# A change to a kernel

A Trainium2 kernel in raw Bass. Each change is traced through the code before it is run; then its result is given, and at the end why.

## The inputs

From the reference program:

~~~python
D_MODEL = 1024
BATCH = 1
SEQ = 256
DEPTH = 1
MEM_LEN = 256
POOL_WINDOWS = (2, 4, 8, 16)
POOL_GROUPS = 4
POOL_GROUP_DIM = D_MODEL // 8
POOL_DIM = POOL_GROUPS * POOL_GROUP_DIM
MLA_HEADS = 8
QK_NOPE_DIM = 128
QK_ROPE_DIM = 64
V_HEAD_DIM = 128
Q_LORA_RANK = 384
KV_LORA_RANK = 256
MLA_V_DIM = MLA_HEADS * V_HEAD_DIM
ROPE_THETA = 10000.0
Q_BLOCK = 128
XATTN_HEADS = 4
XATTN_HEAD_DIM = 128
XATTN_DIM = XATTN_HEADS * XATTN_HEAD_DIM
N_BRANCHES = 3
IN_SPLIT_SIZES = (POOL_DIM, Q_LORA_RANK, KV_LORA_RANK, QK_ROPE_DIM, XATTN_DIM, N_BRANCHES * D_MODEL)
D_IN = sum(IN_SPLIT_SIZES)
N_GROUPS = 4
EXPERTS_PER_GROUP = 8
N_EXPERTS = N_GROUPS * EXPERTS_PER_GROUP
TOP_K = 2
D_EXPERT = D_MODEL // 4
MOE_BLOCK = 128
RMS_EPS = 1e-6
NEG_INF = -1e30
N_HEADS = 16
HEAD_DIM = D_MODEL // N_HEADS
N_MIXERS = 2
CHUNK = 64
LEFT_CHUNKS = 8
BAND = (LEFT_CHUNKS + 1) * CHUNK
REL_CLIP = 128
N_REL = (CHUNK - 1) + REL_CLIP + 1
N_A_LAYERS = (DEPTH + N_MIXERS - 1) // N_MIXERS
def setup_inputs(seed=0):
    out = dict(first_inputs(seed))
    for name, value in second_inputs(seed + 1).items():
        if name != "x":
            out[name + "_2"] = value
    return out
def setup_inputs(seed=0):
    import zlib
    import numpy as np
    out = dict(_drawn_inputs(seed))
    spreads = {}
    factors = {'gate_b': 3.337,
     'mem_norm_g': 2.777,
     'b_router_group': 8.0,
     'b_router_expert': 2.71,
     'g_post_mix_2': 3.501,
     'g_pre_ffn_2': 3.595,
     'g_post_ffn_2': 4.84}
    for name, (base, spread) in spreads.items():
        noise = np.random.default_rng([zlib.crc32(name.encode()), seed]).standard_normal(out[name].shape)
        drawn = base * np.exp(spread * noise) if base else spread * noise
        out[name] = __import__('jax').numpy.asarray(drawn.astype(out[name].dtype))
    for name, factor in factors.items():
        out[name] = (out[name] * factor).astype(out[name].dtype)
    return out
~~~

## The kernel

This version passes the check below. Parts that the changes do not touch are left out, as marked.

~~~python
from contextlib import ExitStack
import numpy as np
import concourse.bass as bass
from concourse import mybir
F = mybir.dt.float32
FR = mybir.dt.float32r
I32 = mybir.dt.int32
ALU = mybir.AluOpType
ACT = mybir.ActivationFunctionType
AX = mybir.AxisListType.X
P = 128
RAW = 7
# ... lines 13 to 15 left out
PIECES = 4
AHEAD = 3
FILL_X = 2
# ... lines 19 to 25 stand in the diff
MAGIC = 12582912.0
ABSENT = 3.0e38
TAKEN = 2.0e38
PI_IN = 3.1415925
TWO_PI_1 = 6.28125
# ... lines 31 to 37 stand in the diff
    c[:, C_ID:C_ID + P] = np.eye(P)
    c[:, C_TRI:C_TRI + P] = np.triu(np.ones((P, P)), 1)
    c[:, C_ONE] = 1.0
    causal = np.where(np.tril(np.ones((P, P))) > 0, 0.0, NEG)
    c[:, C_MASK:C_MASK + P] = causal
    c[:, C_MASK + 2 * P:C_MASK + 3 * P] = causal
    c[:, C_IOTA:C_IOTA + CAP] = np.arange(CAP)
# ... lines 45 to 54 left out
class Points:
# ... lines 56 to 60 left out
    def up(self, name, *key):
        if name not in self.sems:
            self.sems[name] = self.semaphore("p_" + name.replace(" ", "_"))
        n = self.count[name] = self.count.get(name, 0) + 1
        assert self.real or (name, key) not in self.value, (name, key)
        self.value[name, key] = n
        self.latest = (self.sems[name], n)
        return self.sems[name], 1
    def at(self, name, *key):
        return (self.sems[name], self.value[name, key]) if self.real else (None, 1)
    def own(self):
        return self.latest
class Counting:
# ... lines 74 to 76 left out
    wait_ge = then_inc = matmul = transpose = copy = activation = tensor_copy = tensor_tensor = nothing
# ... lines 78 to 81 left out
        self.unit, self.first, self.rows, self.k0, self.last = unit, first, rows, k0, last
class Weights:
    def __init__(self):
        self.units, self.pieces, self.run, self.raws, self.key, self.total = [], [], {}, {}, {}, {}
# ... lines 86 to 98 left out
    def whole(self, key, src):
        self.raws[key], self.key[len(self.units)] = len(self.units), key
        self.units.append((src, tuple(src.shape[1:]), False))
    def plan(self):
        freed = [u for u in range(self.dense_end) if self.units[u][2]]
        self.slot, self.before, self.nth = [0] * self.dense_end, [None] * self.dense_end, []
# ... lines 105 to 124 left out
        for z, (src, _, _) in zip(self.slot, self.units):
# ... lines 126 to 132 left out
    wt = Weights()
# ... lines 134 to 148 left out
    for key, w in (("uk", w_uk), ("uv", w_uv)):
# ... lines 150 to 164 left out
    wt.dense_end, wt.dense_pieces = len(wt.units), len(wt.pieces)
    for g in range(8):
        for key, w in (("eg", w_gate_e), ("eu", w_up_e), ("ed", w_down_e)):
            for n in range(4 * g, 4 * g + 4):
                wt.whole((key, n), w[0, n].rearrange("(p k) n -> p k n", p=P))
    wt.expert_end = len(wt.units)
# ... lines 171 to 182 left out
def whole(steps):
    for _ in steps:
        pass
def beside(main, fill, n):
    for _ in main:
        for _ in range(n):
            next(fill, None)
def build(nc, x, mem, positions, w_in, gate_b, w_uq, w_uk, w_uv, pool_w, w_mem_kv, w_br_pool, w_br_mla,
          w_br_mem, w_out, w_gate_e, w_up_e, w_down_e, w_qkv, w_o, w_gate, w_up, w_down,
          gvec, grow, w_route, b_route, rel_ext, cst, cst_pool, out, force_general=False):
# ... lines 193 to 197 left out
def program(nc, ctx, x, mem, positions, gate_b, gvec, grow, w_route, b_route, rel_ext, cst, out, wt,
            w_gate_e, w_up_e, w_down_e, force_general):
    def sb(name, shape, dt=F):
        return ctx.enter_context(nc.sbuf_tensor(name, shape, dt))
    def sem(name):
        return ctx.enter_context(nc.semaphore(name))
    points = Points(sem)
    up, at, own = points.up, points.at, points.own
    bank = [ctx.enter_context(nc.psum_tensor(f"ps{i}", [P, 512], F)) for i in range(8)]
    raw = sb("raw", [P, RAW, 2048])
    with ExitStack() as rounded:
        wh, wl, fra, frb = (rounded.enter_context(nc.sbuf_tensor(n, s, FR)) for n, s in (
            ("wh", [P, PIECES, 1024]), ("wl", [P, PIECES, 1024]), ("fra", [P, 8192]), ("frb", [P, 4096])))
    ext = sb("ext", [P, EXT, 2048])
    hT = [fra[:, a:a + 2048].rearrange("p (t n) -> p t n", t=8) for a in (0, 2048)]
# ... lines 213 to 218 left out
    X = sb("X", [P, 2, 1024])
    H = sb("H", [P, 2, 1024])
    junk = sb("junk", [P, 1024])
    C = sb("C", [P, C_END])
    G = sb("G", [P, G_END])
# ... lines 224 to 228 left out
    gb = sb("gb", [P, 2, 1024])
    rt = sb("rt", [P, 640])
    flag = sb("flag", [P, 1], I32)
    S = [S3[:, i, :] for i in range(3)]
    scr = S3[:, 0:2, :].rearrange("p a n -> p (a n)")
    PT = [junk[:, 0:512], junk[:, 512:1024]]
    ident = C[:, C_ID:C_ID + P]
    half = st[:, 88:90]
    posf = st[:, 92:94]
    cosb, sinb = cs[:, 0, :, :], cs[:, 1, :, :]
    def rms(name):
        k = st[:, RMS[name]:RMS[name] + 8]
        return k[:, 0:4], k[:, 4:8]
# ... lines 242 to 273 left out
    MO = ext[:, 8, :].rearrange("p (i n) -> p i n", i=2)
    AE = [S[0][:, 0:256], S[1][:, 0:256]]
    AT = [S[0][:, 256:512], S[1][:, 256:512]]
    bias = big[:, 0:4096].rearrange("p (h n) -> p h n", h=16)
    qT = big[:, 4096:6144].rearrange("p (t n) -> p t n", t=8)
    kT = big[:, 6144:8192].rearrange("p (t n) -> p t n", t=8)
# ... lines 280 to 288 left out
    tri, ones = C[:, C_TRI:C_TRI + P], C[:, C_ONE:C_ONE + 1].to_broadcast([P, P])
# ... lines 290 to 309 left out
    s_slot = [sem(f"s_slot{z}") for z in range(RAW + EXT + BIG)]
    def landed(u):
        return s_slot[wt.slot[u]], wt.nth[u]
    def released(u):
        if wt.units[u][2]:
            return at("wl", wt.final[u])
        key = wt.key[u]
        return at("taken", key[0], key[1] // 4) if key[0] in ("eg", "eu", "ed") else at("taken", key)
    s_load = {n: sem("s_" + n) for n in ("mem0", "mem1", "gvec", "cst", "x0", "x1", "pos", "gate0", "gate1", "gffn",
                                         "gfin", "wr", "br", "pm", "pf", "bias", "out")}
    def have(name, n=1):
        return s_load[name], 16 * n
    last = {key: run[-1] for key, run in wt.run.items()}
    LATE = wt.dense_pieces
    branches = [(br, c) for br in (0, 2, 1) for c in range(2)]
# ... lines 325 to 330 stand in the diff
        return at("taken", "poolc") if g == 3 else at("pooled", g)
    def mixed_at(h):
        return at("taken", "poolw") if h == 3 else at("mixed", h)
    def sync(e, real):
        def fetch(u):
            if wt.before[u] is not None:
                e.wait_ge(*released(wt.before[u]))
# ... lines 338 to 342 left out
            else:
                e.dma_start(dst, src).then_inc(s_slot[wt.slot[u]], 16)
        def load(name, dst, src):
            e.dma_start(dst, src).then_inc(s_load[name], 16)
        def gate_bias(n):
# ... lines 348 to 352 left out
            if n == 4:
                e.wait_ge(*at("values", "m", 7))
# ... lines 355 to 422 left out
    def tensor(e, real):
        tenant = {}
        def enter(b, *freed):
            if tenant.get(b):
                e.wait_ge(*at(*tenant[b]))
            tenant[b] = freed
        def warm(n, b, src=None):
            src = C if src is None else src
            enter(b)
            for _ in range(n):
                e.matmul(bank[b][:, 0:P], src[:, 0:P], src[:, 0:P], start=True, stop=True)
        def turn(name, src, nt, banks, ready, freed="lo", only=None):
            n = 0
            for a in range(0, nt, 4) if only is None else only:
                for i in range(2):
                    k = min(4, nt - a)
                    b = banks[n]
                    n += 1
                    enter(b, freed, name, a, i)
                    for point in ready[i]:
                        e.wait_ge(*point)
                    for j in range(k):
                        t = e.transpose(bank[b][:, P * j:P * j + P], src[:, i, P * (a + j):P * (a + j) + P], ident)
                    t.then_inc(*up("turn", name, a, i))
        def two_term(o, pairs, first, final, check=True):
# ... lines 448 to 450 left out
        def tokens(key, d, y, freed, ready=(), later=()):
# ... lines 452 to 472 left out
        def features(key, b0, y, freed, ready=(), later=()):
            yh, yl = y
            m = wt.units[wt.pieces[wt.run[key][0]].unit][1][1] // P
            for q in wt.run[key]:
                p = wt.pieces[q]
                h, l = halves(q)
                for point in ready if p.k0 == 0 else later if p.k0 == 4 else ():
                    e.wait_ge(*point)
                e.wait_ge(*at("wl", q))
                for kk in range(p.rows):
                    for j in range(m):
                        k, sl = p.k0 + kk, slice(P * j, P * j + P)
                        if k == 0 and j % 2 == 0:
                            enter(b0 + j // 2, *freed, j // 2)
                        t = two_term(bank[b0 + j // 2][:, 256 * (j % 2):256 * (j % 2) + 256],
                                     ((h[:, kk, sl], yh[:, k]), (h[:, kk, sl], yl[:, k]), (l[:, kk, sl], yh[:, k])),
                                     k == 0 and j % 2 == 0, k == wt.total[key] - 1, check=False)
                t.then_inc(*up("piece", q))
                yield
# ... lines 492 to 628 left out
        for _ in range(2):
# ... lines 630 to 633 left out
        for _ in range(2):
# ... lines 635 to 662 left out
        def count():
            enter(6, "counted")
            e.matmul(bank[6][:, 64:96], ones, M[:, 0, :], start=True, stop=False)
            e.matmul(bank[6][:, 64:96], ones, M[:, 1, :], start=False, stop=True).then_inc(*up("count"))
        def gather(g):
            z = g % 2
            e.wait_ge(*at("sel", g))
            if g == 0:
                e.wait_ge(*at("h2", 1))
                e.wait_ge(*at("h2 rest"))
# ... lines 673 to 679 left out
        def gather_weights(g):
# ... lines 681 to 684 left out
            t.then_inc(*up("CM turned", g))
# ... lines 686 to 698 left out
        def experts_down(g):
            z = g % 2
            enter(1, "AT", g)
            e.wait_ge(*at("expert a", g))
# ... lines 703 to 708 stand in the diff
            for c in range(2):
                enter(2 + c, ("YE act", "YE dve")[c], g)
                for k in range(2):
# ... lines 712 to 716 left out
        def combine(g):
            for c in range(2):
                e.wait_ge(*at(("YE act", "YE dve")[c], g))
                for i in range(2):
# ... lines 721 to 724 left out
                    if g == 7:
                        t.then_inc(*up("combined", i, c))
            if g < 7:
                t.then_inc(*up("combined", g))
# ... lines 729 to 737 left out
                gather(g + 1)
            experts_down(g)
            combine(g)
# ... lines 741 to 750 stand in the diff
            yield from qk(1, 1)
            yield from qk(3, 0)
            yield from vals(1, 1)
        def r_scores(h, b):
# ... lines 755 to 760 stand in the diff
                             kT[o:o + 64, h // 2, 0:P * (i + 1)], start=True, stop=True)
            t.then_inc(*up("scores", "r", h))
        def r_values(h):
            b = (h // 2) % 2
            if h % 2 == 0:
                enter(6 + b, "finished", "r", h + 1)
            o = 64 * (h % 2)
            e.wait_ge(*at("PT", "r", h))
            causal_values(bank[6 + b][o:o + 64, 0:256], H[:, 0, 64 * h:64 * h + 64],
                          H[:, 1, 64 * h:64 * h + 64], PT[h % 2]).then_inc(*up("values", "r", h))
        def wide(q, acc, freed, y, first, final, ready):
# ... lines 772 to 774 left out
            for i in range(2):
                for c in range(2):
# ... lines 777 to 780 left out
                    t = two_term(bank[2 * c + i][:, :], ((a, wh_), (b, wh_), (a, wl_)), first, final)
                    if final and (i, c) != (1, 1):
                        t.then_inc(*up("piece", q, i, c))
            t.then_inc(*up("piece", q))
        def o_tile(k):
# ... lines 786 to 791 stand in the diff
        for step, _ in enumerate(attention("r", 16, r_scores, causal, r_values)):
            if step < 8:
                for _ in range(FILL_B[step]):
                    next(fill, None)
# ... lines 796 to 813 left out
    def general_tensor(e):
        wg, wu = (v.rearrange("p (k n) -> p k n", k=8) for v in (wg_, wu_))
        wd = wd_.rearrange("p (k n) -> p k n", k=2)
        e.wait_ge(*at("MO", 1, 1))
# ... lines 818 to 840 left out
    def scalar(e, real):
        split, limit_q = [0], [LATE]
        def split_to(n):
            while split[0] <= min(n, limit_q[0] - 1):
                q = split[0]
                p = wt.pieces[q]
# ... lines 847 to 853 stand in the diff
                split[0] += 1
        def stream(key):
            for q in wt.run[key]:
                split_to(q + AHEAD)
                yield
        def square(acc, part, scratch, *point):
            e.activation(scratch[:, 0:part.shape[-1]], part, ACT.Square, accum_out=acc).then_inc(*up("squared", *point))
        def keep(dst, b, key, *point):
            e.wait_ge(*key)
            e.copy(dst, b).then_inc(*up("kept", *point))
        def two(b):
            return bank[b][:, :].rearrange("p (j n) -> p j n", j=2)
        def high(name, dst, nt, banks, gcol, only=None):
            n = 0
            for a in range(0, nt, 4) if only is None else only:
                for i in range(2):
                    k = min(4, nt - a)
                    v = bank[banks[n]][:, 0:k * P].rearrange("p (k n) -> p k n", k=k)
                    n += 1
                    o = dst[:, a:a + k, P * i:P * i + P]
                    e.wait_ge(*at("turn", name, a, i))
                    if gcol is None:
                        t = e.copy(o, v)
                    else:
                        for j in range(k):
                            t = e.activation(o[:, j, :], v[:, j, :], ACT.Copy, scale=G[:, gcol + a + j:gcol + a + j + 1])
                    t.then_inc(*up("hi", name, a, i))
        def attention(name, heads, width, exps, finish):
            for step in range(heads + 3):
                if 0 <= step - 2 < heads:
                    h = step - 2
                    e.wait_ge(*at("turned", name, h))
                    e.copy(PT[h % 2][:, 0:width], bank[5][:, 0:width]).then_inc(*up("PT", name, h))
# ... lines 887 to 898 left out
        def x_exps(h):
            e.wait_ge(*at("maximum", "x", h))
            for i in range(2):
                t = e.activation(S[h % 3][:, 256 * i:256 * i + 256], bank[4][:, 256 * i:256 * i + 256], ACT.Exp,
                                 bias=mx(h)[:, i:i + 1], scale=float(128 ** -0.5), accum_out=sums(h)[0][:, i:i + 1])
# ... lines 904 to 929 left out
        def latents():
# ... lines 931 to 947 left out
            for i in range(2):
                for j in range(2):
                    t = e.activation(ck[0][:, j, P * i:P * i + P], bank[6][:, 256 * i + P * j:256 * i + P * j + P], ACT.Copy,
                                     scale=G[:, G_KV + j:G_KV + j + 1])
# ... lines 952 to 974 left out
        def pooling():
# ... lines 976 to 978 left out
            for g in range(5):
                if g < 4:
                    keep(pT[:, g, :], bank[4 + g % 2][:, 0:256], pooled(g), "pT", g)
                if g:
# ... lines 983 to 985 left out
                    e.copy(yp[0][:, h, :], gts[0][h % 2][:, 0:256]).then_inc(*up("yp hi", h))
        def gate(n):
            yield from stream(("gate", *branches[n]))
            for i, g in enumerate(gts[n // 5]):
                e.wait_ge(*at("biased", n, i))
                e.activation(g, g, ACT.Tanh, scale=0.5).then_inc(*up("tanh", n, i))
# ... lines 992 to 1008 left out
        for _ in range(2):
# ... lines 1010 to 1013 left out
        for _ in range(2):
# ... lines 1015 to 1018 left out
        for c in range(2):
            for i in range(2):
                e.wait_ge(*at("x1", c, i))
                if (c, i) != (0, 0):
                    e.wait_ge(*own())
                square(rms("h2")[0][:, 2 * c + i:2 * c + i + 1], X[:, i, 512 * c:512 * c + 512], junk[:, 0:512], "h2", c, i)
# ... lines 1025 to 1031 stand in the diff
        e.wait_ge(*at("group maximum"))
        for i in range(2):
            t = e.activation(E4[:, i, :], gl[:, i, :], ACT.Exp, bias=ng[:, i, :], accum_out=gs[:, i, :])
        e.wait_ge(*at("expert maximum"))
        for i in range(2):
            t = e.activation(E32[:, i, :], EM[:, i, :], ACT.Exp, bias=nm[:, i, :])
        t.then_inc(*up("route exp"))
        def gather(g):
            e.wait_ge(*at("gathered", g, 0))
            e.copy(XE[g % 2][:, 0:4, :], bank[2][:, :].rearrange("p (j n) -> p j n", j=4)).then_inc(*up("XE act", g))
        gather(0)
        for g in range(8):
# ... lines 1044 to 1049 left out
            e.wait_ge(*at("CM turned", g))
            e.copy(CM[z], bank[1][:, 0:256]).then_inc(*up("CM", g))
            if g < 7:
                gather(g + 1)
            e.wait_ge(*at("AT turned", g))
            e.copy(AT[z], bank[1][:, 0:256]).then_inc(*up("AT", g))
            e.wait_ge(*at("down", g))
            e.copy(YE[0], bank[2][:, :]).then_inc(*up("YE act", g))
        if real:
# ... lines 1059 to 1081 stand in the diff
            yield from vals(1, 1)
        def r_finish(h):
            if h % 2:
# ... lines 1085 to 1091 stand in the diff
        for step, _ in enumerate(attention("r", 16, 384, causal_exps("r"), r_finish)):
            if step < 8:
                for _ in range(FILL_B[step]):
                    next(fill, None)
# ... lines 1096 to 1101 left out
        for i in range(2):
            for c in range(2):
                e.wait_ge(*(at("piece", q_o) if (i, c) == (1, 1) else at("piece", q_o, i, c)))
# ... lines 1105 to 1113 left out
        for c in range(12):
            z = c % 2
            if c < 11:
                whole(stream(("fg", c)))
                e.wait_ge(*at("piece", last["fg", c]))
                if c:
                    e.wait_ge(*at("al", c - 1))
                e.activation(S[0], bank[4 + 2 * z][:, :], ACT.Silu).then_inc(*up("silu", c, 0))
                whole(stream(("fu", c)))
                e.wait_ge(*at("a", c, 0))
                e.copy(ah[z].rearrange("p k n -> p (k n)"), S[1]).then_inc(*up("ah", c))
# ... lines 1125 to 1127 left out
        for i in range(2):
            for c in range(2):
                e.wait_ge(*(at("piece", q_f) if (i, c) == (1, 1) else at("piece", q_f, i, c)))
                e.wait_ge(*(at("squared", "ffn", 1) if (i, c) == (0, 0) else own()))
# ... lines 1132 to 1142 left out
    def vector(e, real):
        split, limit_q = [0], [LATE]
        def split_to(n):
            while split[0] <= min(n, limit_q[0] - 1):
                q = split[0]
                h, l = halves(q)
                e.wait_ge(*at("wh", q))
                e.tensor_tensor(l, piece_view(q), h.bitcast(F), ALU.subtract).then_inc(*up("wl", q))
                split[0] += 1
        def stream(key):
            for q in wt.run[key]:
                split_to(q + AHEAD)
                yield
        def square(acc, part, *point):
# ... lines 1157 to 1163 stand in the diff
            n = 0
            for a in range(0, nt, 4) if only is None else only:
                for i in range(2):
                    k = min(4, nt - a)
                    v = bank[banks[n]][:, 0:k * P].rearrange("p (k n) -> p k n", k=k)
                    n += 1
                    h, l = (d[:, a:a + k, P * i:P * i + P] for d in dst)
                    e.wait_ge(*at("hi", name, a, i))
                    if gcol is None:
                        t = e.tensor_tensor(l, v, h.bitcast(F), ALU.subtract)
                    else:
                        for j in range(k):
                            t = e.scalar_tensor_tensor(l[:, j, :], v[:, j, :], G[:, gcol + a + j:gcol + a + j + 1],
                                                       h[:, j, :].bitcast(F), ALU.mult, ALU.subtract)
                    t.then_inc(*up("lo", name, a, i))
# ... lines 1179 to 1218 left out
        e.wait_ge(*have("mem1"))
# ... lines 1220 to 1225 left out
        e.wait_ge(*have("x1"))
        e.wait_ge(*at("squared dve", "mem"))
        square(rms("x")[0][:, 1:2], X[:, 1, :], "x")
        e.wait_ge(*at("turn", "mem", 4, 1))
        for i in range(2):
            scaled("x", H, X, i)
        e.wait_ge(*have("pos"))
        e.wait_ge(*have("cst"))
# ... lines 1234 to 1238 left out
        for f, shift in ((0, 0.25), (1, 0.0)):
            o = cs[:, f, :, :]
            e.wait_ge(*own())
            e.tensor_scalar(fr[1], fr[0], float(1 / (2 * np.pi)), shift, ALU.mult, ALU.add).then_inc(*up("angle", f, "turns"))
            for c in (MAGIC, -MAGIC):
                e.wait_ge(*own())
                e.tensor_scalar(fr[1], fr[1], c, None, ALU.add).then_inc(*up("angle", f, c))
            for n, c in enumerate((TWO_PI_1, TWO_PI_2, TWO_PI_3)):
                e.wait_ge(*own())
                e.scalar_tensor_tensor(o, fr[1], -c, fr[0] if n == 0 else o, ALU.mult, ALU.add).then_inc(*up("angle", f, n))
            if f == 0:
                e.wait_ge(*own())
                e.tensor_scalar(o, o, float(np.pi / 2), None, ALU.add).then_inc(*up("angle", f, "cosine"))
            e.wait_ge(*own())
            e.tensor_scalar(o, o, PI_IN, -PI_IN, ALU.min, ALU.max).then_inc(*(up("angles") if f else up("angle", f, "in")))
        whole(stream(("mkv", 1)))
        low("x", hT, 8, (4, 5, 6, 7), G_MIX)
        whole(stream("xq"))
# ... lines 1257 to 1263 stand in the diff
            yield from stream("kvd")
# ... lines 1265 to 1271 stand in the diff
                e.tensor_scalar(lat2[:, i, :], src[:, 0:256], rms("kv")[1][:, i:i + 1], None, ALU.mult)
                x1, x2, ct, sn = src[:, 256:288], src[:, 288:320], cosb[:, i, :], sinb[:, i, :]
                e.tensor_tensor(tm[:, 0:32], x1, ct, ALU.mult)
# ... lines 1275 to 1283 left out
            e.wait_ge(*at("hi", "lat2", 0, 1))
            for i in range(2):
# ... lines 1286 to 1289 left out
                t.then_inc(*up("lo", "lat2", 0, i))
            e.memset(krT[0][64:128, :], 0.0)
            e.memset(krT[1][0:64, :], 0.0)
            e.wait_ge(*at("kr turned"))
# ... lines 1294 to 1297 left out
            for i in range(2):
# ... lines 1299 to 1304 left out
                e.wait_ge(*(at("piece", last["uqr"], 0) if i == 0 else at("piece", last["uqr"])))
# ... lines 1306 to 1373 left out
        for _ in range(2):
# ... lines 1375 to 1378 left out
        for _ in range(2):
# ... lines 1380 to 1383 left out
        def first_residual(c, i):
            xs = X[:, i, 512 * c:512 * c + 512]
            e.wait_ge(*(at("piece", last["out", c], 0) if i == 0 else at("piece", last["out", c])))
            e.tensor_tensor(xs, xs, bank[(2, 0)[c] + i][:, :], ALU.add).then_inc(*up("x1", c, i))
        def turned_residual(a, i):
            e.wait_ge(*at("turn", "x1", a, i))
            e.tensor_copy(x1T[:, a:a + 4, P * i:P * i + P],
                          bank[4 + a // 2 + i][:, :].rearrange("p (j n) -> p j n", j=4)).then_inc(*up("x1T", "x1", a, i))
        def gains(c, i):
            k8 = slice(64 * c, 64 * c + 64)
            e.tensor_tensor(H[:, i, :].rearrange("p (k c) -> p k c", k=8)[:, :, k8],
                            X[:, i, :].rearrange("p (c k) -> p k c", k=8)[:, :, k8],
                            gb[:, 0, :].rearrange("p (c k) -> p k c", k=8)[:, :, k8], ALU.mult).then_inc(*up("h2 gains", c, i))
        for i in range(2):
            first_residual(0, i)
        e.wait_ge(*have("wr"))
        e.tensor_tensor(wr, wr, G[:, G_ROUTE:G_ROUTE + 8].unsqueeze(2).to_broadcast([P, 8, 36]), ALU.mult).then_inc(
# ... lines 1401 to 1404 left out
        e.wait_ge(*have("gffn"))
# ... lines 1406 to 1410 left out
        gains(1, 0)
        first_residual(1, 1)
        for i in range(2):
            turned_residual(4, i)
        n_route = [0]
        def routed():
# ... lines 1417 to 1423 stand in the diff
                *up("L", i))
        e.wait_ge(*own())
        e.tensor_reduce(g1, gl, AX, ALU.max).then_inc(*routed())
# ... lines 1427 to 1456 left out
        e.tensor_scalar(PX, M, -1000.0, 1000.0, ALU.mult, ALU.add).then_inc(*routed())
        e.scalar_tensor_tensor(H[:, 1, :].rearrange("p (k c) -> p k c", k=8)[:, :, 64:128],
                               X[:, 1, :].rearrange("p (c k) -> p k c", k=8)[:, :, 64:128], rms("h2")[1][:, 1:2],
                               gb[:, 0, :].rearrange("p (c k) -> p k c", k=8)[:, :, 64:128], ALU.mult,
                               ALU.mult).then_inc(*up("h2 rest"))
# ... lines 1462 to 1479 left out
        def select(g):
            z = g % 2
            s = [sel[z][:, a:a + 128].rearrange("p (e s) -> p e s", e=4) for a in (0, 128, 256, 384)]
            if g > 1:
                e.wait_ge(*at("CM turned", g - 2))
# ... lines 1485 to 1503 left out
        for g in range(8):
# ... lines 1505 to 1511 left out
            e.tensor_tensor(AE[z], AE[z], bank[0][:, 256:512], ALU.mult).then_inc(*up("expert a", g))
            if g < 7:
# ... lines 1514 to 1552 stand in the diff
            if h % 2:
                k = h // 2
# ... lines 1555 to 1562 stand in the diff
            if step < 8:
                for _ in range(FILL_B[step]):
                    next(fill, None)
            if step == 7:
                whole(fill)
            if step in TILE_AT:
                k = TILE_AT[step]
                split_to(wt.run["o", k // 2][k % 2] + AHEAD)
# ... lines 1571 to 1577 stand in the diff
                    t.then_inc(*up("normed " + name, i, c))
                e.wait_ge(*own())
                e.tensor_tensor(X[:, i, :], X[:, i, :], H[:, i, :], ALU.add).then_inc(*up("added", name, i))
        add_normed("o", 0, have("pm"))
        for i in range(2):
            scaled("ffn", H, X, i)
        split_to(wt.run["o", 3][1] + AHEAD)
        low("ffn", hT, 8, (4, 5, 6, 7), G_FFN2)
        for c in range(12):
            z = c % 2
            if c < 11:
                whole(stream(("fg", c)))
                whole(stream(("fu", c)))
                e.wait_ge(*at("piece", last["fu", c]))
# ... lines 1592 to 1594 left out
                e.tensor_tensor(S[1], S[0], bank[5 + 2 * z][:, :], ALU.mult).then_inc(*up("a", c, 0))
                e.wait_ge(*at("ah", c))
                e.tensor_tensor(al[z].rearrange("p k n -> p (k n)"), S[1], ah[z].rearrange("p k n -> p (k n)").bitcast(F),
                                ALU.subtract).then_inc(*up("al", c))
# ... lines 1599 to 1601 left out
    def general_vector(e):
        e.wait_ge(*at("YE act", 7))
        e.wait_ge(*at("MO", 1, 1))
        e.tensor_copy(WC, W).then_inc(f_end, 1)
        e.wait_ge(f_end, 1)
        e.tensor_copy(MO, X[:, :, :]).then_inc(f_end, 1)
        e.wait_ge(f_end, 2)
        e.sem_clear(f_end)
        with e.Fori(0, 32):
# ... lines 1611 to 1616 left out
            for i in range(2):
                for c in range(2):
                    o = MO[:, i, 512 * c:512 * c + 512]
                    e.scalar_tensor_tensor(o, bank[2 + 2 * i + c][:, :], WC[:, i, 0:1], o, ALU.mult,
                                           ALU.add).then_inc(f_end, 1)
# ... lines 1622 to 1628 left out
    def gpsimd(e, real):
        def root(name, i, width, n=1, more=False):
            ss, r = rms(name)
            if more:
                e.tensor_tensor(ss[:, i:i + n], ss[:, i:i + n], ss[:, i + 2:i + 2 + n], ALU.add).then_inc(*up("sum", name, i))
                e.wait_ge(*own())
# ... lines 1635 to 1643 stand in the diff
            root(name, 0, 1024)
            e.wait_ge(*at("squared dve", name))
            root(name, 1, 1024)
        for name, width in (("q", 384), ("kv", 256)):
            e.wait_ge(*at("squared", name, 1))
# ... lines 1649 to 1661 stand in the diff
            e.wait_ge(*at("squared", "o", i, 1))
            root("o", i, 1024, more=True)
        for i in range(2):
            e.wait_ge(*at("squared", "ffn", i))
            root("ffn", i, 1024)
        for i in range(2):
            e.wait_ge(*at("squared", "out", i, 1))
# ... lines 1669 to 1674 left out
    block = ctx.enter_context(nc.Block())
    @block.sync
    def _(e):
# ... lines 1678 to 1680 left out
    def _(e):
# ... lines 1682 to 1684 left out
    def _(e):
# ... lines 1686 to 1688 left out
    def _(e):
# ... lines 1690 to 1692 left out
    def _(e):
        points.begin()
        gpsimd(e, True)
def kernel(**inputs):
# ... lines 1697 to 1706 left out
    rel_ext = np.stack([rel_ext[:, 127 - p:383 - p] for p in range(P)])
    route = np.concatenate([a["w_router_group"][0], a["w_router_expert"][0]], axis=1)
    arrays = {
        "x": a["x"], "mem": a["mem"], "positions": np.ascontiguousarray(a["positions"].reshape(2, P).T),
        "w_in": a["w_in"], "gate_b": a["gate_b"], "w_uq": a["w_uq"], "w_uk": a["w_uk"], "w_uv": a["w_uv"],
        "pool_w": a["pool_w"], "w_mem_kv": a["w_mem_kv"], "w_br_pool": a["w_br_pool"], "w_br_mla": a["w_br_mla"],
        "w_br_mem": a["w_br_mem"], "w_out": a["w_out"], "w_gate_e": a["w_gate_e"], "w_up_e": a["w_up_e"],
# ... lines 1714 to 1720 stand in the diff
        "b_route": np.ascontiguousarray(np.concatenate([a["b_router_group"], a["b_router_expert"]], axis=1)),
        "rel_ext": np.ascontiguousarray(rel_ext), "cst": c, "cst_pool": pool,
    }
# ... lines 1724 to 1730 left out
~~~

## The check

Each version is built for the chip and then run in the instruction-level simulator with its race detector on. The run must end, and the outputs must be finite and agree with the reference within bounds. A version can fail by a data race, a semaphore race, a deadlock, NaN or inf, wrong values, a read of memory that it has not written, or a refusal by the build. The simulator fills memory that was never written with NaN and refuses most reads of bytes that still belong to an earlier tile. The race detector takes semaphore waits and drains, with what follows from them, as order. Queue order serves between TensorE's matmuls and transposes, except in the row-tile case below; on another engine it does not order a compute instruction's write after an earlier compute instruction's read, whatever the distance. It also counts as data races, when nothing orders them, two engines on one PSUM bank and 32-partition quadrant, reads included; two matmuls from different row tiles of one tiling mode into one bank and quadrant; and two Pool instructions in which different Q7 cores both read or both write the same 16 partitions, the cores being counted from each operand's start partition. A wait on an engine's compute instruction covers its earlier compute instructions. Most reads of SBUF or PSUM bytes last written under another tensor's name are refused, padding included.

## Change 1, to the kernel above

~~~diff
--- before.py
+++ after.py
@@ -19,7 +19,7 @@
 FILL_M = 2
 FILL_B = (2, 1, 2, 1, 2, 1, 2, 1)
 TILE_AT = {7: 0, 8: 1, 10: 2, 12: 3, 14: 4, 15: 5, 18: 6}
-WARM = (24, 16, 32, 18)
+WARM = (24, 16, 12, 18)
 CAP = 32
 NEG = -1.0e30
 EPS = 1e-6
@@ -31,7 +31,7 @@
 TWO_PI_2 = float(np.float32(2 * np.pi - 6.28125))
 TWO_PI_3 = float(2 * np.pi - 6.28125 - float(np.float32(2 * np.pi - 6.28125)))
 C_ID, C_TRI, C_ONE, C_MASK, C_IOTA, C_RANK, C_INVF, C_END = np.cumsum([0, 128, 128, 1, 384, 32, 32, 32]).tolist()
-G_MIX, G_MEM, G_Q, G_KV, G_POOL, G_MIX2, G_FFN2, G_ROUTE, G_END = np.cumsum([0, 8, 8, 3, 2, 4, 8, 8, 8]).tolist()
+G_MIX, G_MEM, G_Q, G_KV, G_POOL, G_MIX2, G_FFN2, G_ROUTE, G_FIN, G_END = np.cumsum([0, 8, 8, 3, 2, 4, 8, 8, 8, 8]).tolist()
 RMS = {n: 8 * i for i, n in enumerate(("mem", "x", "q", "kv", "h2", "fin", "pre", "o", "ffn", "out"))}
 def shape_constants():
     c = np.zeros((P, C_END), np.float32)
@@ -325,6 +325,13 @@
     f_go, f_w, f_t, f_h, f_g, f_s, f_a, f_y, f_end, f_done = (
         sem(n) for n in ("f_go", "f_w", "f_t", "f_h", "f_g", "f_s", "f_a", "f_y", "f_end", "f_done"))
     limit = -1 if force_general else CAP
+    rr, q_scale = rms("pre")[1][:, 2:4], rms("fin")[1][:, 2:4]
+    krow = rt[:, 64:320]
+    diag = rt[:, 320:576]
+    turned_rows = [S[i].rearrange("p (k n) -> p k n", k=4) for i in range(2)]
+    under_split = {wt.key[u][0:1] + (wt.key[u][1] // 4,): u
+                   for u in range(wt.expert_end) for z in range(4)
+                   if wt.slot[u] == RAW + z and RAW + z not in wt.slot[u + 1:wt.expert_end]}
     def causal_parts(s):
         return s[:, 0:128], s[:, 128:384]
     def pooled(g):
@@ -703,6 +710,8 @@
             for k in range(2):
                 t = e.transpose(bank[1][:, P * k:P * k + P], AE[z].rearrange("p (c k) -> p k c", k=2)[:, k, :], ident)
             t.then_inc(*up("AT turned", g))
+            if g == 7:
+                warm(WARM[2], 3)
             for n in range(4):
                 e.wait_ge(*landed(wt.raws["ed", 4 * g + n]))
             e.wait_ge(*at("AT", g))
@@ -741,10 +750,11 @@
         if real:
             with e.If(flag_value > limit):
                 general_tensor(e)
-        warm(WARM[2], 0)
-        turn("pre", H, 8, (4, 5, 6, 7), [[at("scaled", "pre", i)] for i in range(2)])
+        for c in range(2):
+            turn("pre", MO, 8, (2 * c, 2 * c + 1), [[at("MO", i, c)] for i in range(2)], freed="gained", only=(4 * c,))
         def qk(c, d):
-            yield from features(("qkv", c), 2 * d, hT, ("kept", "qk", c), [at("lo", "pre", 0, 1)], [at("lo", "pre", 4, 1)])
+            yield from features(("qkv", c), 2 * d, hT, ("kept q" if c < 2 else "kept k", c),
+                                [at("lo", "pre", 0, 1)], [at("lo", "pre", 4, 1)])
         def vals(c, d):
             yield from tokens(("qkv", 4 + c), d, hT, ("kept", "v2", c))
         def second_half():
@@ -755,6 +765,7 @@
             enter(b, "masked", "r", h)
             if h % 8 == 0:
                 e.wait_ge(*at("kept", "v2", h // 8, 1))
+                e.wait_ge(*at("kept k", 2 + h // 8, 1))
             o = 64 * (h % 2)
             for i in range(2):
                 t = e.matmul(causal_parts(bank[b])[i], qT[o:o + 64, h // 2, P * i:P * i + P],
@@ -786,6 +797,11 @@
             wide(wt.run["o", k // 2][k % 2], 0, "normed o", (mT[0][:, k, :], mT[1][:, k, :]), k == 0, k == 7,
                  at("finished", "r", 2 * k + 1))
         whole(qk(0, 0))
+        enter(6, "krow")
+        e.wait_ge(*at("diag"))
+        for i in range(2):
+            t = e.matmul(bank[6][:, P * i:P * i + P], ones, diag[:, P * i:P * i + P], start=True, stop=True)
+        t.then_inc(*up("krow turned"))
         whole(qk(2, 1))
         whole(vals(0, 0))
         fill = second_half()
@@ -847,7 +863,8 @@
                 if p.first == 0:
                     e.wait_ge(*landed(p.unit))
                 if q == LATE:
-                    e.wait_ge(*at("combined", 1, 1))
+                    for u in under_split.values():
+                        e.wait_ge(*released(u))
                 if q >= PIECES:
                     e.wait_ge(*at("piece", q - PIECES))
                 e.copy(halves(q)[0], piece_view(q)).then_inc(*up("wh", q))
@@ -1025,7 +1042,7 @@
             if c == 0:
                 whole(out1)
         e.wait_ge(*at("h2 gains", 1, 0))
-        e.wait_ge(*at("root", "h2", 0))
+        e.wait_ge(*at("factor", "h2", 0))
         for i in range(2):
             v = H[:, 0, :] if i == 0 else H[:, 1, :].rearrange("p (k c) -> p k c", k=8)[:, :, 0:64]
             e.activation(v, v, ACT.Copy, scale=rms("h2")[1][:, i:i + 1]).then_inc(*up("h2", i))
@@ -1059,23 +1076,30 @@
             with e.If(flag_value > limit):
                 general_scalar(e)
         limit_q[0] = len(wt.pieces)
-        e.wait_ge(*at("MO", 0, 1))
-        square(rms("fin")[0][:, 0:1], MO[:, 0, :], H[:, 0, :], "fin", 0)
-        split_to(LATE)
-        for i in range(2):
-            e.wait_ge(*at("block 1", i))
-            e.wait_ge(*(at("squared", "fin", 0) if i == 0 else at("squared", "pre", 0)))
-            square(rms("pre")[0][:, i:i + 1], X[:, i, :], junk, "pre", i)
-        high("pre", hT[0], 8, (4, 5, 6, 7), G_MIX2)
+        split_to(LATE + 1)
+        def high_rows(a):
+            for i in range(2):
+                e.wait_ge(*at("gained", "pre", a, i))
+                e.copy(hT[0][:, a:a + 4, P * i:P * i + P], turned_rows[i]).then_inc(*up("hi", "pre", a, i))
+        high_rows(0)
+        split_to(LATE + 2)
+        high_rows(4)
+        for i in range(2):
+            e.wait_ge(*(at("MO", 1, 1) if i == 0 else own()))
+            square(rms("fin")[0][:, i:i + 1], MO[:, i, :], junk, "fin", i)
         def qk(c, d):
             yield from stream(("qkv", c))
-            for j in range(2):
-                keep((qT, kT)[c // 2][:, 4 * (c % 2) + 2 * j:4 * (c % 2) + 2 * j + 2, :], two(2 * d + j),
-                     at("piece", last["qkv", c]), "qk", c, j)
+            for j in range(2 if c < 2 else 0):
+                e.wait_ge(*at("piece", last["qkv", c]))
+                e.copy(qT[:, 4 * c + 2 * j:4 * c + 2 * j + 2, :], two(2 * d + j)).then_inc(*up("kept q", c, j))
         def vals(c, d):
             yield from stream(("qkv", 4 + c))
             for i in range(2):
-                keep(H[:, i, 512 * c:512 * c + 512], bank[2 * d + i][:, :], at("piece", last["qkv", 4 + c]), "v2", c, i)
+                e.wait_ge(*at("piece", last["qkv", 4 + c]))
+                if (c, i) == (0, 0):
+                    e.wait_ge(*at("factors"))
+                e.activation(H[:, i, 512 * c:512 * c + 512], bank[2 * d + i][:, :], ACT.Copy, scale=rr[:, i:i + 1]).then_inc(
+                    *up("kept", "v2", c, i))
         def second_half():
             yield from qk(1, 1)
             yield from qk(3, 0)
@@ -1085,7 +1109,14 @@
                 k = h // 2
                 e.wait_ge(*at("values", "r", h))
                 e.copy(mT[0][:, k, :], bank[6 + k % 2][:, 0:256]).then_inc(*up("out hi", "r", h))
-        whole(qk(0, 0))
+        first = qk(0, 0)
+        for _ in range(2):
+            next(first)
+        for i in range(2):
+            e.wait_ge(*at("block 1", i))
+            e.wait_ge(*own())
+            square(rms("pre")[0][:, i:i + 1], X[:, i, :], junk, "pre", i)
+        whole(first)
         whole(qk(2, 1))
         whole(vals(0, 0))
         fill = second_half()
@@ -1157,7 +1188,7 @@
             e.tensor_tensor_reduce(scr[:, 0:part.shape[-1]], part, part, 1.0, 0.0, ALU.mult, ALU.add, acc).then_inc(
                 *up("squared dve", *point))
         def scaled(name, dst, src, i):
-            e.wait_ge(*at("root", name, i))
+            e.wait_ge(*at("factor", name, i))
             e.tensor_scalar(dst[:, i, :], src[:, i, :], rms(name)[1][:, i:i + 1], None, ALU.mult).then_inc(
                 *up("scaled", name, i))
         def low(name, dst, nt, banks, gcol, only=None):
@@ -1257,7 +1288,7 @@
         def latents():
             yield from stream("qd")
             yield
-            e.wait_ge(*at("root", "q", 0))
+            e.wait_ge(*at("factor", "q", 0))
             for i in range(2):
                 e.tensor_scalar(lat[:, i, :], bank[2 + i][:, 0:384], rms("q")[1][:, i:i + 1], None, ALU.mult).then_inc(
                     *up("lat", i))
@@ -1265,7 +1296,7 @@
             low("lat", cq, 3, (6, 7), G_Q)
             yield True
             yield True
-            e.wait_ge(*at("root", "kv", 0))
+            e.wait_ge(*at("factor", "kv", 0))
             e.wait_ge(*at("sines"))
             for i in range(2):
                 src, tm = bank[i], L3[2][:, 128 * i:128 * i + 128]
@@ -1417,7 +1448,7 @@
             n_route[0] += 1
             return up("route", n_route[0])
         e.wait_ge(*have("br"))
-        e.wait_ge(*at("root", "h2", 0))
+        e.wait_ge(*at("factor", "h2", 0))
         for i in range(2):
             e.wait_ge(*at("logits", i))
             e.scalar_tensor_tensor(L[:, i, :], bank[2 + i][:, 0:36], rms("h2")[1][:, i:i + 1], brow, ALU.mult, ALU.add).then_inc(
@@ -1514,39 +1545,52 @@
                 gather(g + 1)
             e.wait_ge(*at("taken", "ed", g))
             e.tensor_copy(YE[1], bank[3][:, :]).then_inc(*up("YE dve", g))
-        for i in range(2):
-            for c in range(2):
+        limit_q[0] = len(wt.pieces)
+        split_to(LATE)
+        for c in range(2):
+            for i in range(2):
                 cols = slice(512 * c, 512 * c + 512)
                 e.wait_ge(*at("combined", i, c))
                 e.tensor_tensor(MO[:, i, cols], X[:, i, cols], bank[4 + 2 * i + c][:, :], ALU.add).then_inc(*up("MO", i, c))
         if real:
             with e.If(flag_value > limit):
                 general_vector(e)
-        limit_q[0] = len(wt.pieces)
-        e.wait_ge(*at("MO", 1, 1))
-        square(rms("fin")[0][:, 1:2], MO[:, 1, :], "fin")
-        split_to(LATE)
-        e.wait_ge(*have("gfin"))
-        for i in range(2):
-            e.wait_ge(*at("root", "fin", i))
-            e.scalar_tensor_tensor(X[:, i, :], MO[:, i, :], rms("fin")[1][:, i:i + 1], gb[:, 1, :], ALU.mult,
-                                   ALU.mult).then_inc(*up("block 1", i))
-        for i in range(2):
-            scaled("pre", H, X, i)
-        low("pre", hT, 8, (4, 5, 6, 7), G_MIX2)
-        def qk(c):
+        def low_rows(a):
+            gain = G[:, G_MIX2 + a:G_MIX2 + a + 4].unsqueeze(2).to_broadcast([P, 4, P])
+            for i in range(2):
+                e.wait_ge(*at("turn", "pre", a, i))
+                if a:
+                    e.wait_ge(*at("lo", "pre", 0, i))
+                else:
+                    e.wait_ge(*at("gains"))
+                e.tensor_tensor(turned_rows[i], bank[a // 2 + i][:, :].rearrange("p (k n) -> p k n", k=4), gain,
+                                ALU.mult).then_inc(*up("gained", "pre", a, i))
+            for i in range(2):
+                l, h = (t[:, a:a + 4, P * i:P * i + P] for t in (hT[1], hT[0]))
+                e.wait_ge(*at("hi", "pre", a, i))
+                e.tensor_tensor(l, turned_rows[i], h.bitcast(F), ALU.subtract).then_inc(*up("lo", "pre", a, i))
+        low_rows(0)
+        split_to(LATE + 1)
+        low_rows(4)
+        def qk(c, d):
             yield from stream(("qkv", c))
+            for j in range(2 if c > 1 else 0):
+                e.wait_ge(*at("piece", last["qkv", c]))
+                e.tensor_tensor(kT[:, 4 * c + 2 * j - 8:4 * c + 2 * j - 6, :],
+                                bank[2 * d + j][:, :].rearrange("p (j n) -> p j n", j=2),
+                                krow.unsqueeze(1).to_broadcast([P, 2, 256]), ALU.mult).then_inc(*up("kept k", c, j))
         def second_half():
-            yield from qk(1)
-            yield from qk(3)
+            yield from qk(1, 1)
+            yield from qk(3, 0)
             yield from stream(("qkv", 5))
         def r_soften(h):
             s, b = causal_parts(S[h % 3]), causal_parts(bank[4])
             e.wait_ge(*at("scores", "r", h))
             if h == 0:
                 e.wait_ge(*at("bias masked"))
-            e.scalar_tensor_tensor(s[0], b[0], 0.125, bias[:, h, 128:256], ALU.mult, ALU.add)
-            e.scalar_tensor_tensor(s[1], b[1], 0.125, bias[:, h, :], ALU.mult, ALU.add).then_inc(*up("masked", "r", h))
+            e.scalar_tensor_tensor(s[0], b[0], q_scale[:, 0:1], bias[:, h, 128:256], ALU.mult, ALU.add)
+            e.scalar_tensor_tensor(s[1], b[1], q_scale[:, 1:2], bias[:, h, :], ALU.mult, ALU.add).then_inc(
+                *up("masked", "r", h))
             e.wait_ge(*own())
             causal_maximum("r", h)
         def r_finish(h):
@@ -1555,8 +1599,24 @@
                 e.wait_ge(*at("out hi", "r", h))
                 e.tensor_tensor(mT[1][:, k, :], bank[6 + k % 2][:, 0:256],
                                 mT[0][:, k, :].bitcast(F), ALU.subtract).then_inc(*up("finished", "r", h))
-        whole(qk(0))
-        whole(qk(2))
+        first = qk(0, 0)
+        for _ in range(2):
+            next(first)
+        e.wait_ge(*have("gfin"))
+        for i in range(2):
+            e.wait_ge(*at("factor", "fin", i))
+            e.scalar_tensor_tensor(X[:, i, :], MO[:, i, :], rms("fin")[1][:, i:i + 1], gb[:, 1, :], ALU.mult,
+                                   ALU.mult).then_inc(*up("block 1", i))
+        whole(first)
+        e.wait_ge(*at("factors"))
+        for i in range(2):
+            t = e.tensor_scalar(diag[:, P * i:P * i + P], ident, rr[:, i:i + 1], None, ALU.mult)
+        t.then_inc(*up("diag"))
+        second = qk(2, 1)
+        next(second)
+        e.wait_ge(*at("krow turned"))
+        e.tensor_copy(krow, bank[6][:, 0:256]).then_inc(*up("krow"))
+        whole(second)
         whole(stream(("qkv", 4)))
         fill = second_half()
         for step, _ in enumerate(attention("r", 16, r_soften, causal_parts, r_finish)):
@@ -1571,7 +1631,7 @@
         def add_normed(name, row, ready):
             e.wait_ge(*ready)
             for i in range(2):
-                e.wait_ge(*at("root", name, i))
+                e.wait_ge(*at("factor", name, i))
                 for c in range(2):
                     t = e.scalar_tensor_tensor(H[:, i, 512 * c:512 * c + 512], bank[2 * c + i][:, :],
                                                rms(name)[1][:, i:i + 1], gb[:, row, 512 * c:512 * c + 512], ALU.mult, ALU.mult)
@@ -1635,9 +1695,12 @@
             e.tensor_scalar(ss[:, i:i + n], ss[:, i:i + n], 1.0 / width, EPS, ALU.mult, ALU.add).then_inc(
                 *up("mean", name, i))
             e.wait_ge(*own())
-            e.tensor_tensor(r[:, i:i + n], ss[:, i:i + n], half[:, 0:n], ALU.pow).then_inc(*up("root", name, i))
+            e.tensor_tensor(r[:, i:i + n], ss[:, i:i + n], half[:, 0:n], ALU.pow).then_inc(*up("factor", name, i))
         e.memset(gb[:, 0, 0:P], 0.0).then_inc(*up("zeroed"))
         e.memset(half, -0.5).then_inc(*up("half"))
+        e.wait_ge(*have("gvec"))
+        e.tensor_tensor(G[:, G_MIX2:G_MIX2 + 8], G[:, G_MIX2:G_MIX2 + 8], G[:, G_FIN:G_FIN + 8], ALU.mult).then_inc(
+            *up("gains"))
         e.wait_ge(*own())
         for name in ("mem", "x"):
             e.wait_ge(*at("squared", name, 0))
@@ -1649,13 +1712,16 @@
             root(name, 0, width, 2)
         e.wait_ge(*at("squared", "h2", 1, 1))
         root("h2", 0, 1024, 2, more=True)
-        e.wait_ge(*at("squared", "fin", 0))
-        root("fin", 0, 1024)
-        e.wait_ge(*at("squared dve", "fin"))
-        root("fin", 1, 1024)
+        for i in range(2):
+            e.wait_ge(*at("squared", "fin", i))
+            root("fin", i, 1024)
         for i in range(2):
             e.wait_ge(*at("squared", "pre", i))
             root("pre", i, 1024)
+        e.wait_ge(*own())
+        e.tensor_tensor(rr, rms("fin")[1][:, 0:2], rms("pre")[1][:, 0:2], ALU.mult).then_inc(*up("both factors"))
+        e.wait_ge(*own())
+        e.tensor_scalar(q_scale, rr, 0.125, None, ALU.mult).then_inc(*up("factors"))
         e.wait_ge(*have("bias"))
         e.memset(bias[0:64, :, 192:256], NEG).then_inc(*up("bias masked"))
         for i in range(2):
@@ -1714,7 +1780,7 @@
         "w_down_e": a["w_down_e"], "w_qkv": a["w_qkv_2"], "w_o": a["w_o_2"], "w_gate": a["w_gate_2"],
         "w_up": a["w_up_2"], "w_down": a["w_down_2"],
         "gvec": cols("mix_norm_g", "mem_norm_g", "q_norm_g", "kv_norm_g", "pool_scale", "g_pre_mix_2", "g_pre_ffn_2",
-                     "ffn_norm_g"),
+                     "ffn_norm_g", "final_norm_g"),
         "grow": np.ascontiguousarray(np.stack([a["ffn_norm_g"][0], a["final_norm_g"], a["g_post_mix_2"][0],
                                                a["g_post_ffn_2"][0]])),
         "w_route": np.ascontiguousarray(route.reshape(8, P, 36).transpose(1, 0, 2)).reshape(P, 288),
~~~

### Trace

1. The diff, hunk by hunk.
- `WARM[2]` goes from 32 to 12. `G_FIN` adds 8 columns to `G`.
- New views: `rr`, `q_scale` (spare columns 2:4 of the "pre" and "fin" factors), `krow = rt[:, 64:320]`, `diag = rt[:, 320:576]`, `turned_rows` over `S[0]`, `S[1]`, and `under_split`.
- TensorE: the warm-up moves to bank 3 at g = 7. "pre" turns `MO` into banks 0 to 3. `qk` frees by "kept q"/"kept k". `r_scores` gains a wait. A `krow` matmul goes to bank 6.
- ScalarE: waits on `released(u)`, `high_rows`, both "fin" squares, `kept q`, scaled values, and "pre" squares inside `first`.
- VectorE: an early `split_to(LATE)`, `MO` with c outermost, `low_rows`, `kept k`, `q_scale`, `block 1` inside `first`, `diag`, the `krow` copy.
- Pool: "root" is renamed "factor", plus gains, `rr` and `q_scale`. Host: `final_norm_g` is appended to `gvec`.

2. Does the algebra hold? The old input was MO·fin·g_fin·pre·g_mix2. The new one is MO·(g_fin·g_mix2), with rr = fin·pre put back three ways: queries by `q_scale` = 0.125·rr, keys by `krow`, values by `scale=rr[:, i:i + 1]`. `ones` times a diagonal block gives each column its token's rr on every partition. Column order 8,8,3,2,4,8,8,8,8 matches the `gvec` names. The body of `cols` is left out. The values agree on paper.

3. Warm-up at g = 7: `enter(3)` waits on tenant ("YE dve", 6) and leaves an empty tenant. The following `enter(3, "YE dve", 7)` then skips its wait, but the earlier wait already covers the reader. No conflict on bank 3.

4. Can the late pieces overwrite expert weights? `wh` and `wl` hold 8192 floats together, freed before `ext` is placed, so they lie under `ext` slots 0 to 3. `under_split` takes the last expert unit of each slot `RAW + 0..3`, and ScalarE waits `released(u)` for each at q = LATE. VectorE's `wl` waits on "wh". `hT` lies in slots 4 and 5; its writes follow "gained", "turn", "MO", "combined". These are ordered.

5. Banks of the turn: c = 0 uses 0 and 1; c = 1 uses 2 and 3. `low_rows` reads `bank[a // 2 + i]`: 0, 1, then 2, 3. The tenants ("gained", "pre", a, i) are waited on when `qk(0,0)` enters 0, 1 and `qk(2,1)` enters 2, 3. Later keys also match: kept q 0, kept k 2, kept v2 0, kept q 1, kept k 3.

6. `turned_rows` reuse: at a = 4, `e.wait_ge(*at("lo", "pre", 0, i))` covers VectorE's own read, and that instruction itself waited on "hi", covering ScalarE's read. The old AE and AT readers on TensorE precede the "turn" points. Closed.

7. Deadlock? VectorE waits wh(LATE) before MO. ScalarE reaches it after YE act 7 and the conditional. If `flag_value > limit` were true, `general_tensor` would wait `at("MO", 1, 1)` while VectorE waits on ScalarE's later split, a possible cycle in that branch. Nothing printed shows a count above 32, so this remains conditional. On the ordinary path, wh(LATE+4) needs piece LATE, which needs lo pre 0 1, already issued. "fin" squares lead to "factor", `block 1`, "pre" squares and "factors" without a circle. `diag` precedes TensorE's wait, and `krow turned` precedes VectorE's.

8. Pool: "gains" waits `have("gvec")`, and `low_rows(0)` waits "gains". `rr` and `q_scale` each sit behind `own()`. ScalarE and VectorE wait "factors" before reading. Operands are SBUF, legal for Pool.

9. Scratch and readers: the "fin" squares write `junk` after MO (1,1), then `own()`. The "pre" squares wait "block 1" and `own()`, whose point comes after the "fin" squares. `r_scores` waits both "kept v2" (ScalarE, after kept q) and "kept k". Bank 6: `diag` follows every MO read on VectorE, so TensorE's wait covers them.

10. `krow` on VectorE is written and then read by the same engine:
`e.tensor_copy(krow, bank[6][:, 0:256]).then_inc(*up("krow"))`, `whole(second)`, and inside it `krow.unsqueeze(1).to_broadcast([P, 2, 256])` as an input. Is there a wait on "krow" between? The only taker of that point is the tenant set by `enter(6, "krow")`, collected at the next `enter(6 + b, ...)` in `r_values`, far later. `qk` itself waits only `at("piece", last["qkv", c])`.

11. Does that wait cover the copy through TensorE? It would if TensorE had waited on a VectorE point issued after the copy. A piece holds 1024 floats and `features` with two banks has m = 4, or 512 columns, so a piece is 2 of 8 k rows and a run is 4 pieces. TensorE works qkv 0, then qkv 2, so with pieces numbered in that order qkv 2 has LATE+4 to LATE+7.

12. Run `second`. `next(second)`: q = LATE+4, `split_to(q + AHEAD)` reaches LATE+7, so wl(LATE+4..7) are all issued before the copy. After the copy: q = LATE+5 issues wl(LATE+8), q = LATE+6 issues wl(LATE+9), q = LATE+7 issues wl(LATE+10). Then piece(LATE+7) is awaited. TensorE's `e.wait_ge(*at("wl", q))` up to that piece names wl at most LATE+7, all before the copy.

13. The other waits in between: wh(LATE+8), wh(LATE+9) and wh(LATE+10). ScalarE issues them after piece LATE+4, LATE+5 and LATE+6, by `at("piece", q - PIECES)`. Those pieces again depend on VectorE only through wl(LATE+4..6) and points issued before the copy. ScalarE waits on no VectorE point later than the copy there either. No chain leads from the copy back to VectorE before the multiply at j = 0.

14. Can queue order serve? The Trainium skill's Vector engine page says the drain between instructions does not make a same-engine read-after-write safe. It reports that one intervening op removed the stale read in measurement. Three subtractions do stand between, so stale values on silicon are doubtful. The check, however, takes semaphore waits and drains as order and grants queue order to TensorE alone. The kernel elsewhere puts `own()` between such pairs, for instance before `causal_maximum`. Here it is missing.

15. Remaining places: `diag` goes to TensorE through its point, and `q_scale` is read after "factors". The old contents of `rt` are defined in omitted lines, but VectorE's "turn" waits cover every earlier accessor on TensorE and VectorE.

16. Weighing: the `krow` read is unordered on every schedule and lies on the ordinary path. The general-branch cycle needs an overflow that nothing printed shows. The forecast is a data race on `krow` between VectorE's copy and its key multiplication.

Verdict before the run: it fails with a data race (chance of passing: 13 in 100).

### Result

The version failed with a data race.

~~~text
RaceCondition: Single-core race (core 0)
READ(rt) without proper synchronization with prior op WRITE(rt) which is DVE instruction #446, but this READ is only synchronized with DVE instructions through #445.
Prior Instruction I-7552 : DVE TensorCopy wait:S[p_krow_turned]>=1 out=[dt.float32@rt_set+64:[[640, 128], [1, 256]]] in=[dt.float32@ps6_set:[[512, 128], [1, 256]]]  update:S[p_krow]++1
Current Instruction I-7560 : DVE TensorTensor wait:S[p_piece]>=111 out=[dt.float32@big_set+6144:[[9984, 128], [1, 512]]] in=[dt.float32@ps2_set:[[512, 128], [1, 512]], dt.float32@rt_set+64:[[640, 128], [0, 2], [1, 256]]] op=AluOpType.mult  update:S[p_kept_k]++1
~~~

## Trying a fix

Steps 10 to 13 found it. DVE instruction #446 is I-7552, the `krow` copy that raises `p_krow`. I-7560, the first key multiplication, waits only for `p_piece` at 111, which covers DVE through #445. A wait on the copy's own point must precede that read.

~~~diff
--- before.py
+++ after.py
@@ -1617,4 +1617,5 @@
         e.wait_ge(*at("krow turned"))
         e.tensor_copy(krow, bank[6][:, 0:256]).then_inc(*up("krow"))
+        e.wait_ge(*own())
         whole(second)
         whole(stream(("qkv", 4)))
~~~

`own()` directly after the copy names `p_krow`, so both multiplications of key piece 2 and the later ones of piece 3 follow the completed write. The wait adds no increment and cannot close a cycle, because its point comes from an instruction already issued on VectorE. The remaining risk is a second fault behind the first: a race in the attention that uses `q_scale` and `kT`, or wrong values. The printed waits there look complete. Chance of passing: 87 in 100.

The patched version passed the check.

The passing run confirms that the copy's own point was the missing order; the patched version was not run on a chip. The patch cures the fault, but the subtractions of the stream between the copy and the multiplication now wait too, where a wait before the multiplication would have left them free.

## Why change 1 failed

The deciding rule is the check's: semaphore waits and drains order, and queue order serves TensorE alone. Before the change no VectorE-made row was read here: the scaling came before the transposes, and ScalarE copied the keys out of PSUM without `krow`.

On a chip the Trainium skill's Vector engine page says the drain does not make such a read safe, but measured one intervening instruction as removing the stale read. Three subtractions likely intervene, so probably only the checker objects (not run).

The trace in hindsight. The forecast was right, and the passing run of the patched version bears it out. Steps 10 to 13 decided it and hold. Recounted: 1024/512 gives 2 rows a piece and 4 pieces a run.

The numbering in steps 11 and 12, the overlay in step 4 and the earlier use of `rt` in step 15 rest on left-out lines; the patched version's run showed no fault there.

Step 7's conditional cycle is not settled. The patched version keeps VectorE's wait on a late `wh` before MO, and its run ended without a deadlock, but nothing shown says that the branch was taken.

To carry over. When a change has an engine other than TensorE write bytes that the same engine reads later, at whatever distance, find between them a drain, or a wait on that write's own point or on a later point of that engine, reached directly or through another engine's waits. A wait on another engine's later work may reach back only to instructions before the write.
